# A change to a kernel

A Trainium2 kernel in raw Bass. Each change is traced through the code before it is run; then its result is given, and at the end why.

## The inputs

From the reference program:

~~~python
D_MODEL = 1024
BATCH = 1
SEQ = 512
DEPTH = 1
N_META = 16
ATT_HEADS = 8
ATT_HEAD_DIM = D_MODEL // 16
ATT_WIDTH = ATT_HEADS * ATT_HEAD_DIM
KV_LATENT = D_MODEL // 8
IDX_HEADS = 4
IDX_DIM = D_MODEL // 16
TOPK_MAX = 256
Q_BLOCK = 128
ML_HEADS = 4
ML_V_DIM = D_MODEL // 8
ML_QK_DIM = ML_V_DIM // 2
ML_WIDTH = ML_HEADS * ML_V_DIM
ML_CHUNK = 64
CONV_WIDTH = 4
GATE_SOFTCAP = 15.0
M_INIT = -1e30
D_FF = ((8 * D_MODEL // 3 + 255) // 256) * 256
LN_EPS = 1e-5
IN_SIZES = (ATT_WIDTH, KV_LATENT, IDX_HEADS * IDX_DIM, IDX_DIM, IDX_HEADS,
            2 * ML_HEADS * ML_QK_DIM, ML_WIDTH, ML_WIDTH, ML_HEADS, ML_HEADS)
D_IN = sum(IN_SIZES)
kernel_name = "hymba_dsa_mlstm_macaron_deepnorm"
_drawn_inputs = setup_inputs
def setup_inputs(seed: int = 0) -> dict:
    key = jax.random.key(seed)
    ks = jax.random.split(key, 24)
    beta = (8 * DEPTH) ** -0.25
    f32 = jnp.float32
    def nrm(k, shape, scale):
        return jax.random.normal(k, shape, f32) * scale
    return {
        "x": nrm(ks[0], (BATCH, SEQ, D_MODEL), 1.0),
        "meta_tokens": nrm(ks[1], (N_META, D_MODEL), 1.0),
        "ln1_g": 1.0 + nrm(ks[2], (DEPTH, D_MODEL), 0.02),
        "ln1_b": nrm(ks[3], (DEPTH, D_MODEL), 0.02),
        "ffn1_w_gate": nrm(ks[4], (DEPTH, D_MODEL, D_FF), D_MODEL ** -0.5),
        "ffn1_w_up": nrm(ks[5], (DEPTH, D_MODEL, D_FF), D_MODEL ** -0.5),
        "ffn1_w_down": nrm(ks[6], (DEPTH, D_FF, D_MODEL), D_FF ** -0.5 * beta),
        "w_in": nrm(ks[7], (DEPTH, D_MODEL, D_IN), D_MODEL ** -0.5),
        "w_uk": nrm(ks[8], (DEPTH, ATT_HEADS, ATT_HEAD_DIM, KV_LATENT), ATT_HEAD_DIM ** -0.5),
        "w_uv": nrm(ks[9], (DEPTH, ATT_HEADS, KV_LATENT, ATT_HEAD_DIM), KV_LATENT ** -0.5),
        "kv_norm_g": 1.0 + nrm(ks[10], (DEPTH, KV_LATENT), 0.02),
        "conv_w": nrm(ks[11], (DEPTH, CONV_WIDTH, 2 * ML_HEADS * ML_QK_DIM), CONV_WIDTH ** -0.5),
        "b_igate": nrm(ks[12], (DEPTH, ML_HEADS), 0.1),
        "b_fgate": jnp.linspace(3.0, 6.0, ML_HEADS, dtype=f32)[None, :] + nrm(ks[13], (DEPTH, ML_HEADS), 0.1),
        "ml_norm_g": 1.0 + nrm(ks[14], (DEPTH, ML_WIDTH), 0.02),
        "w_out": nrm(ks[15], (DEPTH, D_MODEL, D_MODEL), D_MODEL ** -0.5 * beta),
        "ln2_g": 1.0 + nrm(ks[16], (DEPTH, D_MODEL), 0.02),
        "ln2_b": nrm(ks[17], (DEPTH, D_MODEL), 0.02),
        "ffn2_w_gate": nrm(ks[18], (DEPTH, D_MODEL, D_FF), D_MODEL ** -0.5),
        "ffn2_w_up": nrm(ks[19], (DEPTH, D_MODEL, D_FF), D_MODEL ** -0.5),
        "ffn2_w_down": nrm(ks[20], (DEPTH, D_FF, D_MODEL), D_FF ** -0.5 * beta),
        "ln3_g": 1.0 + nrm(ks[21], (DEPTH, D_MODEL), 0.02),
        "ln3_b": nrm(ks[22], (DEPTH, D_MODEL), 0.02),
    }
def setup_inputs(seed=0):
    import zlib
    import numpy as np
    out = dict(_drawn_inputs(seed))
    spreads = {}
    factors = {'kv_norm_g': 8.0,
     'b_igate': 64.0,
     'ml_norm_g': 44.838,
     'ln2_g': 2.832,
     'ln2_b': 2.835,
     'ln3_g': 7.568,
     'ln3_b': 7.78}
    for name, (base, spread) in spreads.items():
        noise = np.random.default_rng([zlib.crc32(name.encode()), seed]).standard_normal(out[name].shape)
        drawn = base * np.exp(spread * noise) if base else spread * noise
        out[name] = __import__('jax').numpy.asarray(drawn.astype(out[name].dtype))
    for name, factor in factors.items():
        out[name] = (out[name] * factor).astype(out[name].dtype)
    return out
~~~

## The kernel

This version passes the check below. Parts that the changes do not touch are left out, as marked.

~~~python
from contextlib import ExitStack
import numpy as np
import concourse.bass as bass
from concourse import mybir
F32 = mybir.dt.float32
F32R = mybir.dt.float32r
ALU = mybir.AluOpType
ACT = mybir.ActivationFunctionType
AX = mybir.AxisListType
P = 128
D = 1024
KT = D // P
N_META = 16
SEQ = 512
T = N_META + SEQ
# ... lines 16 to 20 left out
TOPK = min(256, SEQ // 4)
# ... lines 22 to 56 left out
def build(nc, a, out):
    ctx = ExitStack()
    with ctx:
        def sb(name, shape, dt=F32, scope=ctx):
            return scope.enter_context(nc.sbuf_tensor(name, shape, dt))
        def sem(name):
            return ctx.enter_context(nc.semaphore(name))
        ps = ctx.enter_context(nc.psum_tensor("ps", [P, 8, 512], F32))
# ... lines 65 to 70 left out
        sil = sb("sil", [P, 2, T])
        ht = sb("ht", [P, 2, T])
        ident = sb("ident", [P, P])
# ... lines 74 to 83 left out
        def moving(v, p):
            if p == 0:
                return [(e, HT, v[:, e * HT:(e + 1) * HT]) for e in range(2)]
            return [(0, SEQ, v[:, N_META:T])]
# ... lines 88 to 92 left out
        with ExitStack() as s:
            xin = sb("xin", [P, NT, D], F32, s)
# ... lines 95 to 97 left out
        with ExitStack() as s:
# ... lines 99 to 109 left out
            sc = sb("sc", [P, sum(END[1:])], F32, s)
            rows = sb("rows", [P, 2, T], F32, s)
            kvg = sb("kvg", [P, LAT], F32, s)
            bg = sb("bg", [P, 8], F32, s)
            wi = sb("wi", [P, NT, IDX_H], F32, s)
            gate = sb("gate", [P, NT, 8], F32, s)
            gate2 = sb("gate2", [P, NT, 4], F32, s)
            tok = sb("tok", [P, NT, 12], F32, s)
            top8 = sb("top8", [P, 2, 8], F32, s)
            keep8 = sb("keep8", [P, 2, 8], F32, s)
            crms = sb("crms", [P, 2, NT], F32, s)
            smax = sb("smax", [P, NT, ATT_H], F32, s)
            nmax = sb("nmax", [P, NT, ATT_H], F32, s)
            rsum = sb("rsum", [P, NT, ATT_H], F32, s)
            rinv = sb("rinv", [P, NT, ATT_H], F32, s)
            bst = sb("bst", [P, ML_H * 4, 6], F32, s)
            mv = sb("mv", [P, ML_H * 4, 2], F32, s)
            mls = sb("mls", [P, 3, ML_H * 4], F32, s)
# ... lines 128 to 137 stand in the diff
        TP0 = [0]
        for G in range(GROUPS):
            TP0.append(TP0[-1] + G // 2 + 2)
        sel = wt_flat[:, 0:4 * P]
        selp = wt_flat[:, 4 * P:6 * P]
        esp = wt_flat[:, 6 * P:6 * P + 2 * SEQ].rearrange("p (c q) -> p c q", c=2)
        qs = wt_flat[:, 6 * P + 2 * SEQ:6 * P + 4 * SEQ].rearrange("p (c q) -> p c q", c=2)
        st = wt_flat[:, 6 * P + 4 * SEQ:6 * P + 4 * SEQ + 8 * VW].rearrange("p (j c v) -> p j c v", j=4, c=2)
        qi_flat = qi[:, :, :].rearrange("p c t -> p (c t)")
        wts = qi_flat[:, 0:4 * SEQ].rearrange("p (j g q) -> p j g q", j=4, g=ML_H)
        place = (0, 2, 1, 3)
        kw = sil[:, :, :].rearrange("p e t -> p (e t)")[:, 0:1024].rearrange("p (i f) -> p i f", i=4)
        e_arg, k_arg = sil[0:4, 0, :], sil[0:4, 1, :]
        up = upad[:, :].rearrange("p (c t) -> p c t", c=4)
        nums = upad[:, 0:ML_H * 4 * VW].rearrange("p (h j v) -> p h j v", h=ML_H, j=4)
        pbuf = [qi[:, :, :], upad[:, 0:4 * T].rearrange("p (h t) -> p h t", h=4)]
        pt_flat = v1[:, :, :, :].rearrange("p j h v -> p (j h v)")
# ... lines 155 to 197 left out
        dv = sem("dv")
# ... lines 199 to 239 left out
        ql_ready = sem("ql_ready")
        s_done = sem("s_done")
        s_masked = sem("s_masked")
        nmax_ready = sem("nmax_ready")
        p_ready = sem("p_ready")
        pt_turned = sem("pt_turned")
        pt_even = sem("pt_even")
        pt_odd = sem("pt_odd")
        pv_step = sem("pv_step")
        ol_ready = sem("ol_ready")
        y_done = sem("y_done")
        y_ready = sem("y_ready")
        yt_turned = sem("yt_turned")
        ya_hi = sem("ya_hi")
        ya_lo = sem("ya_lo")
        gb_in = sem("gb_in")
        z_turned = sem("z_turned")
        bst3_done = sem("bst3_done")
# ... lines 258 to 269 stand in the diff
        def landed(u, s, late):
            return 16 * u + (32 - 16 * s + (16 if late and s else 0))
        def filled(eng, use):
            if use % 2 == 0:
                eng.wait_ge(half_done, use // 2 + 1)
            else:
                eng.wait_ge(w_used, MIX0 + use // 2 + 1)
        def keys(r, n, b):
            return ps[0:r, b, 0:n] if n <= 512 else ps[0:r, b:b + 2, 0:n // 2]
        def like_keys(v, n):
            return v if n <= 512 else halves(v)
        def kview(w):
            return w[0].rearrange("(k p) n -> p k n", p=P)
        def slot3(t, s, n):
            return t[:, s, 0:(UW // n if n != P else UW // P) * n].rearrange("p (k n) -> p k n", n=n)
        @block.sync
        def _(sp):
            w_in = kview(a["w_in"])
            w_out = kview(a["w_out"])
            def load_inputs(c):
                w = slice(c * (D // 2), (c + 1) * (D // 2))
                sp.dma_start(xin[0:N_META, 0, w], a["meta_tokens"][:, w]).then_inc(rows_in[c], 16)
                sp.dma_start(xin[:, 1:NT, w], a["x"][0].rearrange("(j p) d -> p j d", p=P)[:, :, w]).then_inc(rows_in[c], 16)
            def slot_free(u, first):
                if not first:
                    sp.wait_ge(w_lo, u - 1)
            def load_gate_up(p, s, f, u, first=False):
# ... lines 297 to 299 left out
                if first and s == 0:
                    load_inputs(0)
                    sp.dma_start(dst[:, 0], g[:, :, bass.ts(f, P)]).then_inc(gate0_in, 16)
                    for k0 in (0, 4):
                        sp.dma_start(dst[:, 1, k0:k0 + 4], v[:, k0:k0 + 4, bass.ts(f, P)]).then_inc(raw_in[s], 16)
                    return
                sp.dma_start(dst[:, 0], g[:, :, bass.ts(f, P)]).then_inc(raw_in[s], 16)
                sp.dma_start(dst[:, 1], v[:, :, bass.ts(f, P)]).then_inc(raw_in[s], 16)
            def load_down(p, half, m, u):
                slot_free(u, False)
                w = kview(a[f"ffn{p // 2 + 1}_w_down"])
                dst = wraw[:, half, 0:DOWN_W].rearrange("p (k n) -> p k n", n=P)
                for k0, k1 in ((0, 6), (6, HALF_FT)):
                    sp.dma_start(dst[:, k0:k1, :],
                                 w[:, half * HALF_FT + k0:half * HALF_FT + k1, bass.ts(m, P)]).then_inc(raw_in[half], 16)
            def ffn(p):
                u0 = UNIT0[p]
                for s in range(2):
                    load_gate_up(p, s, s, u0 + s, first=(p == 0))
                    if p == 0 and s == 0:
                        load_inputs(1)
                if p == 0:
                    load_vectors()
                with sp.Fori(1, FT // 2) as i:
                    for s in range(2):
                        load_gate_up(p, s, 2 * i + s, 2 * i + (u0 + s))
                for half in range(2):
# ... lines 327 to 334 stand in the diff
            def mixer():
                for n in range(MIX_UNITS):
                    u = MIX0 + n
                    s = u % 2
                    slot_free(u, False)
                    dst = slot3(wraw, s, 256)
                    if n == 1:
                        sp.dma_start(dst[:, :, 0:LAT], w_in[:, :, C_CKV:C_CKV + LAT]).then_inc(raw_in[s], 16)
                        sp.dma_start(dst[:, :, LAT:S_IF], w_in[:, :, C_KI:C_KI + S_IF - LAT]).then_inc(raw_in[s], 16)
                        sp.dma_start(dst[:, :, S_IF:256], w_in[:, :, C_IF:C_IF + 8]).then_inc(raw_in[s], 16)
                        continue
                    if n == 3:
                        load_mixer_params()
                    if n < N_PROJ:
                        c0 = {0: C_QI, 2: C_QA, 3: C_QA + 256, 4: C_QK, 5: C_QK + 256, 6: C_V, 7: C_V + 256,
                              8: C_O, 9: C_O + 256}[n]
                        src = w_in[:, :, c0:c0 + 256]
                    else:
                        src = w_out[:, :, (n - N_PROJ) * 256:(n - N_PROJ + 1) * 256]
                    for k0 in (0, 4):
                        sp.dma_start(dst[:, k0:k0 + 4, :], src[:, k0:k0 + 4, :]).then_inc(raw_in[s], 16)
            def load_mixer_params():
                sp.wait_ge(w_used, FFN_UNITS)
                sp.dma_start(wuk[:, :, :], a["w_uk"][0].rearrange("(q two) d c -> (two d) q c", two=2)).then_inc(par_in, 16)
                sp.dma_start(wuv[:, :, :], a["w_uv"][0].rearrange("h c d -> c h d")).then_inc(par_in, 16)
                sp.dma_start(kvg[:, :], a["kv_norm_g"].broadcast_to([P, LAT])).then_inc(par_in, 16)
                sp.dma_start(bg[:, 0:4], a["b_igate"].broadcast_to([P, 4])).then_inc(par_in, 16)
                sp.dma_start(bg[:, 4:8], a["b_fgate"].broadcast_to([P, 4])).then_inc(par_in, 16)
            def load_vectors():
                r = 0
                for name in ("ln1_g", "ln1_b", "ln2_g", "ln2_b"):
                    sp.dma_start(vrows[r:r + KT, :], a[name].rearrange("o (k p) -> (o k) p", p=P)).then_inc(vrows_in, 16)
                    r += KT
                sp.dma_start(vrows[V_MLG:V_CONV, :], a["ml_norm_g"].rearrange("o (k p) -> (o k) p", p=P)).then_inc(vrows_in, 16)
                sp.dma_start(vrows[V_CONV:NV, :], a["conv_w"].rearrange("o j (c p) -> (o j c) p", p=P)).then_inc(vrows_in, 16)
            ffn(0)
# ... lines 371 to 380 stand in the diff
        @block.gpsimd
        def _(pool):
            n_pl = [0]
            def link(ins):
                n_pl[0] += 1
                ins.then_inc(pl, 1)
                pool.wait_ge(pl, n_pl[0])
            def constants():
                link(pool.memset(ident[:, :], 0.0))
                pool.affine_select(out=ident[:, :], in_=ident[:, :], compare_op=ALU.not_equal, fill=1.0,
                                   base=0, pattern=[[-1, P]], channel_multiplier=1).then_inc(const_ready, 1)
                pool.memset(mean_w[:, :], 1.0 / D).then_inc(const_ready, 1)
            def x_lo(k, hi_sem, n, done, p):
                pool.wait_ge(hi_sem, n)
                pool.tensor_tensor(flat(xl[:, k, :], p), flat(x[:, k, :], p), flat(xh[:, k, :], p).bitcast(F32), ALU.subtract)\
                    .then_inc(done, 1)
            def sums(p):
# ... lines 398 to 408 left out
                def add(m, sq_slot, n):
                    pool.wait_ge(s["z_done"], n)
                    pool.tensor_tensor(zs, zs, flat(x[:, m, :], p), ALU.add).then_inc(s["zsum_done"], 1)
                    pool.wait_ge(s["sq_done"], n)
                    pool.tensor_tensor(ss, ss, flat(sil[:, sq_slot, :], p), ALU.add).then_inc(s["sums_done"], 1)
                    pool.wait_ge(s["zsum_done"], n)
                    pool.wait_ge(s["sums_done"], n + 2)
                if p != 1:
                    with pool.Fori(0, KT // 2 - 1) as i:
                        for e in range(2):
                            add(2 * i + e, e, 2 * i + (e + 1))
                    add(KT - 2, 0, KT - 1)
                    return
                for m in range(KT - 1):
                    add(m, m % 2, m + 1)
# ... lines 424 to 426 left out
            def mix_lo(n):
                u = MIX0 + n
                pool.wait_ge(w_hi, u + 1)
                pool.tensor_tensor(wlo[:, u % 2, :], wraw[:, u % 2, :], whi[:, u % 2, :].bitcast(F32), ALU.subtract)\
                    .then_inc(w_lo, 1)
            def mixer():
# ... lines 433 to 474 left out
                mix_lo(8)
                decay_mask(2)
                decay_mask(3)
                mix_lo(9)
                causal_mask(3)
                mix_lo(N_PROJ)
                causal_mask(NT - 1)
                for h in range(ML_H):
                    pool.wait_ge(yml_hi, h + 1)
                    pool.tensor_tensor(xl[:, 4 + h, N_META:T], yml(h), xh[:, 4 + h, N_META:T].bitcast(F32),
                                       ALU.subtract)\
                        .then_inc(yml_lo, 1)
                mix_lo(N_PROJ + 1)
            constants()
            for k in range(KT):
                x_lo(k, xin_hi, k + 1, x_split, 0)
            sums(0)
# ... lines 492 to 502 stand in the diff
            def link(ins):
                n_ac[0] += 1
                ins.then_inc(ac, 1)
                act.wait_ge(ac, n_ac[0])
            def hi(u, s, width, late, first=False):
                act.wait_ge(raw_in[s], landed(u, s, late))
                if not first:
                    act.wait_ge(w_used, u - 1)
                act.activation(whi[:, s, 0:width], wraw[:, s, 0:width], ACT.Copy).then_inc(w_hi, 1)
            def input_hi():
                for k in range(KT):
                    if k == 1:
                        act.wait_ge(gate0_in, 16)
                        act.activation(whi[:, 0, 0:HALF_W], wraw[:, 0, 0:HALF_W], ACT.Copy).then_inc(gate0_hi, 1)
                    if k == KT // 2:
                        act.wait_ge(raw_in[0], 32)
                        act.activation(whi[:, 0, HALF_W:UW], wraw[:, 0, HALF_W:UW], ACT.Copy).then_inc(w_hi, 1)
# ... lines 520 to 522 left out
                    act.activation(xh[:, k, :], x[:, k, :], ACT.Copy).then_inc(xin_hi, 1)
            def ffn(p):
                s, u0, late = F[p], UNIT0[p], p > 0
                def hidden(f, e, first):
# ... lines 527 to 529 left out
                    act.activation(cols(sil[:, e, :], p), bank(4 * e, p), ACT.Silu).then_inc(s["silu_done"], 1)
                    act.wait_ge(s["mul_done"], f + 1)
                    act.activation(flat(hh[:, f, :], p), flat(ht[:, e, :], p), ACT.Copy).then_inc(s["hh_done"], 1)
# ... lines 533 to 564 left out
            def copy_rows(m, e):
                act.wait_ge(z_turned, m + 1)
                act.activation(zrow[:, :, bass.ts(m, P)], ps[:, 4 + e, :].rearrange("p (j c) -> p j c", j=4), ACT.Copy)\
                    .then_inc(z_copied, 1)
            def square(p, m, e):
# ... lines 570 to 572 left out
                act.activation(flat(sil[:, e, :], p), flat(x[:, m, :], p), ACT.Square).then_inc(s["sq_done"], 1)
            def norm(p):
                s = F[p]
                act.wait_ge(s["stats_done"], 1)
                act.activation(cols(sil[:, 0, :], p), bank(4, p), ACT.Square).then_inc(s["mu2_done"], 1)
                act.wait_ge(s["varc_done"], 1)
                act.activation(flat(sil[:, 1, :], p), flat(sil[:, 0, :], p), ACT.Sqrt).then_inc(s["sd_done"], 1)
                for k in range(KT):
# ... lines 581 to 585 left out
                    act.activation(flat(xh[:, k, :], p), xk, ACT.Identity, bias=b, scale=g).then_inc(s["hi_done"], 1)
                    act.activation(xk, xk, ACT.Identity, bias=b, scale=g).then_inc(s["aff_done"], 1)
            def proj_out(n, src, dst, func=ACT.Copy):
                filled(act, n)
                act.activation(dst, src, func).then_inc(proj_evac, 1)
            def mixer():
# ... lines 592 to 594 left out
                for n, (j0, j1) in ((2, (0, 4)), (3, (4, 5))):
# ... lines 596 to 598 left out
                    act.activation(halves(dst) if n == 2 else dst, src, ACT.Copy).then_inc(proj_evac, 1)
# ... lines 600 to 602 left out
                for c in range(2):
                    act.wait_ge(ki_turned, c + 1)
                    r = slice(64 * c, 64 * c + 64)
                    act.activation(kit[r, 0:END[3]], ps[r, 4 + 2 * c, 0:END[3]], ACT.Copy)
                    act.activation(kit[r, END[3]:T], ps[r, 5 + 2 * c, 0:P], ACT.Copy).then_inc(ki_ready, 1)
                proj_out(4, ps[:, 0, :], qa[:, 0, N_META:T])
                for k in range(4 * (NT - 1)):
# ... lines 610 to 614 left out
                    dst = like_keys(sil[0:ROWS[j], k % 2, 0:END[j]], END[j])
                    act.activation(dst, src, ACT.Relu).then_inc(relu_done, 1)
                act.wait_ge(gate_in, 1)
                link(act.activation(gate[:, :, :], gate[:, :, :], ACT.Tanh, scale=1.0 / SOFTCAP))
                link(act.activation(gate2[:, :, :], gate[:, :, 4:8], ACT.Exp, scale=-SOFTCAP))
# ... lines 620 to 622 left out
                act.activation(ct[:, 0:END[3]], ps[:, 4, 0:END[3]], ACT.Copy)
                act.activation(ct[:, END[3]:T], ps[:, 5, 0:P], ACT.Copy).then_inc(ct_ready, 1)
# ... lines 625 to 650 left out
                def copy_num(j):
                    for c, b in ((0, 4), (1, 7)):
                        act.wait_ge(num_done, 2 * (j - 1) + c + 1)
                        act.activation(nums[:, c::2, j - 1, :], ps[:, b, 0:2 * VW].rearrange("p (h v) -> p h v", h=2),
                                       ACT.Copy).then_inc(num_copied, 1)
# ... lines 656 to 658 left out
                act.activation(tok[:, :, 0:4], tt[:, :, 0:4], ACT.Copy)
# ... lines 660 to 684 left out
                for h in range(ATT_H):
# ... lines 686 to 688 left out
                    act.activation(ql[:, h, N_META:T], ps[:, 4 + h % 4, :], ACT.Copy).then_inc(ql_ready, 1)
# ... lines 690 to 699 left out
            def mlstm_hi(h):
                act.wait_ge(yml_ready, h + 1)
                act.activation(xh[:, 4 + h, N_META:T], yml(h), ACT.Copy).then_inc(yml_hi, 1)
            def attention():
                def exps(G, qs):
                    j, g = 1 + G // 2, G % 2
                    n = END[j]
                    for q in qs:
# ... lines 708 to 714 left out
                        act.activation(pbuf[G % 2][:, q, 0:n], sil[:, k % 2, 0:n], ACT.Exp,
                                       bias=nmax[:, j, h:h + 1], scale=ATT_SCALE,
                                       accum_out=rsum[:, j, h:h + 1]).then_inc(p_ready, 1)
                def copy_odd(G, tiles):
                    for i in tiles:
                        t = TP0[G] + i
                        if t % 2 == 1:
# ... lines 722 to 724 left out
                            act.activation(pt_flat[0:ROWS[i], 512:1024], ps[0:ROWS[i], 1, :], ACT.Copy)\
                                .then_inc(pt_odd, 1)
                late = None
                for G in range(GROUPS + 1):
# ... lines 729 to 739 left out
                    if G >= 1:
# ... lines 741 to 744 left out
                            act.wait_ge(y_done, j - 1)
                        act.activation(olt[g], ps[:, 3, :], ACT.Copy).then_inc(ol_ready, 1)
                        if late is not None:
                            att_hi(late)
                            late = None
                        if g == 1:
                            late = j
                att_hi(NT - 1)
            def att_hi(j):
                act.wait_ge(yt_turned, j)
                act.activation(xh[:, 0:4, START[j]:END[j]], ps[:, 2, :].rearrange("p (c r) -> p c r", c=4),
                               ACT.Copy).then_inc(ya_hi, 1)
            input_hi()
            ffn(0)
            norm(0)
            mixer()
            norm(1)
# ... lines 762 to 771 stand in the diff
                w_h, w_l = whi[:, s, col:col + P], wlo[:, s, col:col + P]
                a_h, a_l = data
                for n, (w, v) in enumerate(((w_h, a_h), (w_l, a_h), (w_h, a_l))):
                    if n in passes:
                        for e, width, mov in moving(v[:, k, :], p):
                            mm = pe.matmul(ps[:, b + e, 0:width], w, mov, start=(first and n == 0), stop=(last and n == 2))
                return mm
            X = (xh, xl)
            def turn(k):
                b = 4 + 2 * (k % 2)
                if k >= 2:
                    pe.wait_ge(x_copied, k - 1)
                if k % 4 == 0:
                    pe.wait_ge(rows_in[k // 4], 16 * 2)
                for j in range(NT):
                    dst = ps[:, b, START[j]:END[j]] if j < 4 else ps[:, b + 1, 0:P]
                    tp = pe.transpose(dst, xin[0:ROWS[j], j, k * P:(k + 1) * P], ident[0:ROWS[j], 0:ROWS[j]])
                tp.then_inc(x_turned, 1)
            def ffn(p):
# ... lines 791 to 821 left out
                def gate_up(f, u, e):
                    pe.wait_ge(w_lo, u + 1)
                    if not isinstance(f, int):
# ... lines 825 to 833 left out
                def down(m, b, u):
                    for half in range(2):
                        pe.wait_ge(w_lo, u + (half + 1))
                        for k in range(HALF_FT):
                            kk = half * HALF_FT + k
                            if isinstance(m, int) and m == 0 and kk == FT - 1:
# ... lines 840 to 842 left out
                        if p == 2 and half == 0 and not (isinstance(m, int) and m == 0):
                            turn_z(m - 1, 5 - b // 2, m)
                def turn_z(m, b, n):
                    pe.wait_ge(s["z_done"], n)
                    if not (isinstance(m, int) and m == 0):
                        pe.wait_ge(z_copied, m)
                    for j in range(4):
                        mm = pe.transpose(ps[:, b, j * P:(j + 1) * P], ht[:, b - 4, START[j + 1]:END[j + 1]], ident[:, :])
# ... lines 851 to 855 left out
                if p == 0:
                    pe.wait_ge(vrows_in, 16 * 6)
                    pe.transpose(ps[:, 7, 0:NV], vrows[:, :], ident[0:NV, 0:NV]).then_inc(vec_turned, 1)
# ... lines 859 to 867 left out
            def stats(p):
# ... lines 869 to 875 left out
                for b, v, done in ((4, x[:, KT - 1, :], "z_done"), (6, sil[:, (KT - 1) % 2, :], "sq_done")):
# ... lines 877 to 885 left out
            def by_token(dst, j, w_h, w_l):
                for k in range(KT):
                    t0 = START[j]
                    v_h, v_l = xh[:, k, t0:t0 + P], xl[:, k, t0:t0 + P]
                    for n, (v, w) in enumerate(((v_h, w_h(k)), (v_l, w_h(k)), (v_h, w_l(k)))):
# ... lines 891 to 911 left out
            def mixer():
# ... lines 913 to 928 left out
                for c in range(2):
                    for j in range(NT):
                        b, o = (4 + 2 * c, START[j]) if j < 4 else (5 + 2 * c, 0)
                        c0 = S_KI - 64 * c
                        mm = pe.transpose(ps[:, b, o:o + ROWS[j]], cs[0:ROWS[j], j, c0:c0 + P], ident[0:ROWS[j], 0:ROWS[j]])
# ... lines 934 to 959 left out
                for j in range(NT):
                    dst = ps[:, 4, START[j]:END[j]] if j < 4 else ps[:, 5, 0:P]
                    mm = pe.transpose(dst, cmat[0:ROWS[j], j, :], ident[0:ROWS[j], 0:ROWS[j]])
                mm.then_inc(ct_turned, 1)
                pe.wait_ge(gate_act, 1)
                def turn_rows(src, b):
                    for j in range(NT):
                        dst = ps[0:4, b, START[j]:END[j]] if j < 4 else ps[0:4, b + 1, 0:P]
                        mm = pe.transpose(dst, src[0:ROWS[j], j, 0:4], ident[0:ROWS[j], 0:ROWS[j]])
# ... lines 969 to 976 left out
                for j in range(NT):
                    for c, src in ((0, ig_row), (4, b_row), (8, k_arg)):
                        mm = pe.transpose(ps[:, 6, 12 * j + c:12 * j + c + 4], src[:, START[j]:START[j] + P], ident[0:4, 0:4])
# ... lines 980 to 1042 left out
            def turn_keys():
                pe.wait_ge(esp_ready, 2)
                pe.wait_ge(qk_ready, 4)
                for i in range(4):
                    for c in range(2):
                        o = (i % 2) * 256 + c * P
                        mm = pe.transpose(ps[0:ROWS[i], 4 + 3 * (i // 2), o:o + P], qk[:, 2 + c, START[i]:END[i]], ident[:, :])
# ... lines 1050 to 1101 left out
            def turn_mlstm(heads):
                pe.wait_ge(proj_evac, 2 * N_PROJ)
                for h in heads:
                    pe.wait_ge(hn_ready, h + 1)
                    for j in range(4):
                        mm = pe.transpose(ps[:, h, j * P:(j + 1) * P], nums[:, h, j, 0:ML_DV], ident[:, :])
                    mm.then_inc(hn_turned, 1)
            def attention():
# ... lines 1110 to 1122 left out
                def turn(G, i):
# ... lines 1124 to 1128 left out
                    for q in range(4):
                        mm = pe.transpose(ps[0:ROWS[i], t % 2, q * P:(q + 1) * P], pbuf[G % 2][:, q, START[i]:END[i]],
                                          ident[:, :])
# ... lines 1132 to 1147 left out
                def turn_y(j):
                    pe.wait_ge(y_ready, j)
                    for c in range(4):
                        mm = pe.transpose(ps[:, 2, c * P:(c + 1) * P], yatt[:, c * P:(c + 1) * P], ident[:, :])
# ... lines 1152 to 1166 left out
                            if G >= 1:
                                turn(G - 1, 0)
                                turn(G - 1, 1)
                    if G >= 1:
                        if G == 1:
                            pe.wait_ge(yml_ready, ML_H)
                        for i in range(last_tile + 1):
                            if 2 <= i + 1 <= last_tile:
                                turn(G - 1, i + 1)
                            weigh(G - 1, i)
                        if late is not None:
                            turn_y(late)
                        late = last_tile if (G - 1) % 2 else None
                pe.wait_ge(yml_lo, ML_H)
                pe.wait_ge(s_masked, ATT_H * (NT - 1))
                out_product(N_PROJ, 0, MLSTM_K, True)
                project(late)
# ... lines 1184 to 1189 stand in the diff
            mixer()
# ... lines 1191 to 1196 stand in the diff
            def link(ins):
                n_dv[0] += 1
                ins.then_inc(dv, 1)
                dve.wait_ge(dv, n_dv[0])
            def lo(u, s, width):
                dve.wait_ge(w_hi, u + 1)
                dve.tensor_tensor(wlo[:, s, 0:width], wraw[:, s, 0:width], whi[:, s, 0:width].bitcast(F32), ALU.subtract)\
                    .then_inc(w_lo, 1)
            def inputs():
                for k in range(KT):
                    b = 4 + 2 * (k % 2)
                    if k in (3, 4):
                        w = slice(0, HALF_W) if k == 3 else slice(HALF_W, UW)
                        dve.wait_ge(gate0_hi if k == 3 else w_hi, 1)
                        dve.tensor_tensor(wlo[:, 0, w], wraw[:, 0, w], whi[:, 0, w].bitcast(F32), ALU.subtract)\
                            .then_inc(gate0_lo if k == 3 else w_lo, 1)
                    dve.wait_ge(x_turned, k + 1)
                    dve.tensor_copy(x[:, k, 0:END[3]], ps[:, b, 0:END[3]])
                    dve.tensor_copy(x[:, k, END[3]:T], ps[:, b + 1, 0:P]).then_inc(x_copied, 1)
            def residual(p, m, b, c):
# ... lines 1217 to 1221 left out
                if p == 2 and not (isinstance(m, int) and m < 2):
                    dve.wait_ge(z_turned, m - 1)
                dve.scalar_tensor_tensor(ht[:, b // 2, N_META:T] if p == 2 else z, bank(b, p), c, z, ALU.mult, ALU.add)\
                    .then_inc(F[p]["z_done"], 1)
            def ffn(p):
                s, u0 = F[p], UNIT0[p]
                def hidden(f, e):
                    dve.wait_ge(w_used, f + (u0 + 1))
                    dve.wait_ge(s["silu_done"], f + 1)
                    dve.tensor_tensor(cols(ht[:, e, :], p), bank(4 * e + 2, p), cols(sil[:, e, :], p), ALU.mult)\
                        .then_inc(s["mul_done"], 1)
                    dve.wait_ge(s["hh_done"], f + 1)
                    dve.tensor_tensor(flat(hl[:, f, :], p), flat(ht[:, e, :], p), flat(hh[:, f, :], p).bitcast(F32), ALU.subtract)\
# ... lines 1235 to 1261 left out
                        m = 2 * i + e
                        residual(p, m, 2 * e, 0.5 / ALPHA)
                        if p == 2:
                            row_stats(m - 1)
                        lo(2 * m + (u0 + FT + 3), 1, DOWN_W)
                        lo(2 * m + (u0 + FT + 4), 0, DOWN_W)
                residual(p, KT - 2, 0, 0.5 / ALPHA)
                if p == 2:
                    row_stats(KT - 3)
                lo(u0 + FT + 15, 1, DOWN_W)
                if p == 0:
                    lo(MIX0, 0, UW)
                else:
                    row_stats(KT - 2)
                residual(p, KT - 1, 2, 0.5 / ALPHA)
                if p == 2:
                    row_stats(KT - 1)
            def row_stats(m):
# ... lines 1280 to 1309 stand in the diff
                def centre(k):
                    z = cols(x[:, k, :], p)
                    dve.tensor_tensor(z, z, bank(4, p), ALU.subtract).then_inc(s["sub_done"], 1)
                var = flat(sil[:, 0, :], p)
                dve.wait_ge(s["stats_done"], 2)
                dve.wait_ge(s["mu2_done"], 1)
                dve.tensor_tensor(cols(sil[:, 0, :], p), bank(6, p), cols(sil[:, 0, :], p), ALU.subtract).then_inc(s["var_done"], 1)
                dve.wait_ge(s["var_done"], 1)
                dve.tensor_scalar(var, var, eps, eps, ALU.add, ALU.max).then_inc(s["varc_done"], 1)
                centre(0)
                centre(1)
                dve.wait_ge(s["sd_done"], 1)
                dve.reciprocal(var, flat(sil[:, 1, :], p)).then_inc(s["rstd_done"], 1)
                dve.wait_ge(s["rstd_done"], 1)
                for k in range(KT):
                    if 2 <= k + 1 < KT:
                        centre(k + 1)
                    dve.wait_ge(s["sub_done"], k + 1)
                    dve.tensor_tensor(flat(x[:, k, :], p), flat(x[:, k, :], p), var, ALU.mult).then_inc(s["norm_done"], 1)
            def index_scores():
                dve.wait_ge(proj_evac, 4)
                link(dve.tensor_scalar(wi[:, :, :], cs[:, :, S_WI:S_WI + 4], IDX_SCALE, None, ALU.mult))
                dve.wait_ge(par_in, 16 * 5)
                dve.tensor_tensor(gate[:, :, :], cs[:, :, S_IF:S_IF + 8], bg[:, :].unsqueeze(1).broadcast_to([P, NT, 8]), ALU.add)\
                    .then_inc(gate_in, 1)
                sq = qk_flat[:, 0:NT * LAT].rearrange("p (j c) -> p j c", j=NT)
                link(dve.tensor_tensor(sq, cmat, cmat, ALU.mult))
                link(dve.tensor_reduce(crms[:, 0, :], sq, AX.X, ALU.add))
                dve.tensor_scalar(crms[:, 0, :], crms[:, 0, :], 1.0 / LAT, EPS, ALU.mult, ALU.add).then_inc(c_ms, 1)
# ... lines 1339 to 1341 left out
                link(dve.tensor_tensor(cmat, cmat, crms[:, 0, :].unsqueeze(2).broadcast_to([P, NT, LAT]), ALU.mult))
                dve.tensor_tensor(cmat, cmat, kvg[:, :].unsqueeze(1).broadcast_to([P, NT, LAT]), ALU.mult).then_inc(c_ready, 1)
                for k in range(4 * (NT - 1)):
# ... lines 1345 to 1347 left out
                    src = sil[:, k % 2, 0:END[j]]
                    if h == 0:
                        dve.tensor_scalar(dst, src, wi[:, j, 0:1], None, ALU.mult).then_inc(acc_done, 1)
                    else:
                        dve.wait_ge(acc_done, k)
                        dve.scalar_tensor_tensor(dst, src, wi[:, j, h:h + 1], dst, ALU.mult, ALU.add).then_inc(acc_done, 1)
            def drop_lowest():
                w = sc[:, SC_OFF[1]:SC_OFF[1] + END[1]]
                back = sil[:, 0, 0:END[1]]
                dve.wait_ge(idx_masked, 1)
                dve.wait_ge(keep_ready, 1)
                link(dve.tensor_scalar(back, w[:, ::-1], -1.0, None, ALU.mult))
# ... lines 1360 to 1363 left out
                dve.tensor_scalar(w, back[:, ::-1], (MASKED + TAKEN) / 2, UNPICKED, ALU.is_lt, ALU.mult).then_inc(bias_ready, 1)
            def select(j, r0=0, r1=TOPK // 8):
# ... lines 1366 to 1370 left out
                if r1 == TOPK // 8:
                    dve.tensor_scalar(w, w, (MASKED + TAKEN) / 2, UNPICKED, ALU.is_gt, ALU.mult).then_inc(bias_ready, 1)
            def gate_rows():
                link(dve.memset(m_row, 0.0))
                def fetch(row, b, c):
                    dve.tensor_scalar(row[:, 0:END[3]], ps[0:4, b, 0:END[3]], c, None, ALU.mult)
                    return dve.tensor_scalar(row[:, END[3]:T], ps[0:4, b + 1, 0:P], c, None, ALU.mult)
# ... lines 1378 to 1381 left out
                link(dve.tensor_tensor_scan(b_row, lf_row, m_row, 0.0, ALU.add, ALU.add))
                link(dve.tensor_tensor(ig_row, ig_row, b_row, ALU.subtract))
                link(dve.tensor_tensor_scan(m_row, ig_row, ig_row, -1.0e30, ALU.max, ALU.max))
                link(dve.tensor_scalar(lf_row, m_row, -1.0, None, ALU.mult))
                for j in range(1, NT):
                    dve.tensor_scalar(e_arg[:, START[j]:END[j]], lf_row[:, START[j]:END[j]], m_row[:, START[j] - 1:START[j]],
                                      None, ALU.add)
                for j in range(NT):
                    dve.tensor_scalar(k_arg[:, START[j]:END[j]], ig_row[:, START[j]:END[j]], lf_row[:, END[j] - 1:END[j]],
                                      None, ALU.add)
                dve.scalar_tensor_tensor(b_row, b_row, -1.0, m_row, ALU.mult, ALU.subtract).then_inc(row_ready, 1)
            def convolve(tiles):
                for c in tiles:
                    dve.wait_ge(proj_evac, 8 + c + 1)
                    for t in range(CONV):
                        tap = vec[:, V_CONV + 4 * t + c:V_CONV + 4 * t + c + 1]
                        src = up[:, c, t:t + T]
                        if t == 0:
                            ins = dve.tensor_scalar(qk[:, c, :], src, tap, None, ALU.mult)
                        else:
                            ins = dve.scalar_tensor_tensor(qk[:, c, :], src, tap, qk[:, c, :], ALU.mult, ALU.add)
# ... lines 1403 to 1405 left out
            def arguments(h):
                dve.wait_ge(nm_spread, h + 1)
                for j in range(1, NT):
                    dve.tensor_scalar(wts[:, j - 1, place[h], :], ps[:, 5 + h % 2, (j - 1) * P:j * P], tok[:, j, h:h + 1],
                                      0.0, ALU.add, ALU.min).then_inc(arg_done, 1)
            def decayed_queries():
                dve.wait_ge(esp_ready, 2)
                for c in range(2):
                    dve.wait_ge(qk_ready, c + 1)
                    dve.tensor_tensor(qs[:, c, :], qk[:, c, N_META:T], esp[:, c, :], ALU.mult).then_inc(qs_ready, 1)
            def decayed_keys():
                for i in range(4):
# ... lines 1418 to 1420 left out
                    dve.scalar_tensor_tensor(kw[0:R, i, :].rearrange("p (h d) -> p h d", h=ML_H),
                                             kt.rearrange("p (h d) -> p h d", h=ML_H), K_SCALE,
                                             tok[0:R, i, 8:12].unsqueeze(2).broadcast_to([R, ML_H, 64]),
                                             ALU.mult, ALU.mult).then_inc(kw_ready, 1)
            def states():
# ... lines 1426 to 1428 left out
                for j in range(1, 4):
                    for c in range(2):
                        b, o = (4 + 3 * c, j * VW) if j < 3 else (3, c * VW)
                        e = END[j] - 1 - N_META
                        ins = dve.scalar_tensor_tensor(st[:, j, c, :], st[:, j - 1, c, :], esp[:, c, e:e + 1],
                                                       ps[:, b, o:o + VW], ALU.mult, ALU.add)
# ... lines 1435 to 1437 left out
            def mlstm():
                def weights(j):
# ... lines 1440 to 1443 left out
                    dve.scalar_tensor_tensor(d, ps[:, 5:7, 0:2 * P], K_SCALE, d, ALU.mult, ALU.mult).then_inc(wt_ready, 1)
# ... lines 1445 to 1450 left out
            def mlstm_norm(j0, j1):
                for j in range(j0, j1):
                    dve.wait_ge(num_copied, 2 * (j + 1))
                    for h in range(ML_H):
                        dve.bn_stats(bst[:, h * 4 + j, :], nums[:, h, j, 0:ML_DV]).then_inc(dv, 1)
                        n_dv[0] += 1
                dve.wait_ge(dv, n_dv[0])
                for h in range(ML_H):
                    for j in range(j0, j1):
                        dve.bn_aggr(mv[:, h * 4 + j, :], bst[:, h * 4 + j, :]).then_inc(dv, 1)
                        n_dv[0] += 1
                dve.wait_ge(dv, n_dv[0])
# ... lines 1463 to 1465 left out
                link(dve.scalar_tensor_tensor(hj(mls[:, 0, :]), den, -1.0, den, ALU.mult, ALU.max))
                link(dve.tensor_tensor(hj(mls[:, 0, :]), hj(mls[:, 0, :]), em, ALU.max))
                link(dve.reciprocal(hj(mls[:, 1, :]), hj(mls[:, 0, :])))
                link(dve.tensor_tensor(hj(mls[:, 0, :]), hj(mls[:, 1, :]), hj(mls[:, 1, :]), ALU.mult))
                link(dve.tensor_tensor(hj(mls[:, 0, :]), hj(mls[:, 0, :]), hj(mv[:, :, 1]), ALU.mult))
                dve.tensor_scalar(hj(mls[:, 0, :]), hj(mls[:, 0, :]), EPS, None, ALU.add).then_inc(ml_var, 1)
                dve.wait_ge(ml_sd, 1 if j0 == 0 else 2)
                link(dve.reciprocal(hj(mls[:, 2, :]), hj(mls[:, 0, :])))
                link(dve.tensor_tensor(hj(mls[:, 2, :]), hj(mls[:, 2, :]), hj(mls[:, 1, :]), ALU.mult))
            def normed_mlstm(heads, j0, j1):
                for h in heads:
                    for j in range(j0, j1):
                        q = h * 4 + j
                        v = nums[:, h, j, 0:ML_DV]
                        ins = dve.tensor_scalar(v, v, mv[:, q, 0:1], mls[:, 2, q:q + 1], ALU.subtract, ALU.mult)
                    if j1 == 4:
                        ins.then_inc(hn_ready, 1)
            def gated_mlstm(heads):
                for h in heads:
                    dve.wait_ge(hn_turned, h + 1)
                    g = vec[:, V_MLG + h:V_MLG + h + 1]
                    dve.scalar_tensor_tensor(yml(h), ps[:, h, :], g, sg[:, h, N_META:T], ALU.mult, ALU.mult)\
                        .then_inc(yml_ready, 1)
            def attention():
                def masked(k):
# ... lines 1491 to 1497 left out
                    dst, msk = (like_keys(v, n) for v in (sil[:, k % 2, 0:n], sc[:, SC_OFF[j]:SC_OFF[j] + n]))
                    dve.tensor_tensor_reduce(dst, keys(P, n, 4 + 2 * (k % 2)), msk, 1.0, -3.0e38, ALU.add, ALU.max,
                                             smax[:, j, h:h + 1]).then_inc(s_masked, 1)
                    dve.wait_ge(s_masked, k + 1)
                    dve.tensor_scalar(nmax[:, j, h:h + 1], smax[:, j, h:h + 1], -ATT_SCALE, None, ALU.mult)\
                        .then_inc(nmax_ready, 1)
                def normalise(j):
# ... lines 1505 to 1509 left out
                    dve.tensor_tensor(yatt.rearrange("p (h d) -> p h d", h=ATT_H),
                                      ps[:, 2, :].rearrange("p (h d) -> p h d", h=ATT_H),
                                      rinv[:, j, :].unsqueeze(2).broadcast_to([P, ATT_H, ATT_D]), ALU.mult).then_inc(y_ready, 1)
                def att_lo(j):
                    dve.wait_ge(ya_hi, j)
                    dve.tensor_tensor(xl[:, 0:4, START[j]:END[j]], ps[:, 2, :].rearrange("p (c r) -> p c r", c=4),
                                      xh[:, 0:4, START[j]:END[j]].bitcast(F32), ALU.subtract).then_inc(ya_lo, 1)
# ... lines 1517 to 1578 left out
_INS = ["x", "meta_tokens", "ln1_g", "ln1_b", "ffn1_w_gate", "ffn1_w_up", "ffn1_w_down", "w_in", "w_uk", "w_uv",
        "kv_norm_g", "conv_w", "b_igate", "b_fgate", "ml_norm_g", "w_out", "ln2_g", "ln2_b",
        "ffn2_w_gate", "ffn2_w_up", "ffn2_w_down", "ln3_g", "ln3_b"]
def kernel(**inputs):
# ... lines 1583 to 1590 left out
    out = nc.dram_tensor("out_0", (1, SEQ, D), F32, kind="ExternalOutput").ap()
# ... lines 1592 to 1594 left out
~~~

## The check

Each version is built for the chip and then run in the instruction-level simulator with its race detector on. The run must end, and the outputs must be finite and agree with the reference within bounds. A version can fail by a data race, a semaphore race, a deadlock, NaN or inf, wrong values, a read of memory that it has not written, or a refusal by the build. The simulator fills memory that was never written with NaN and refuses most reads of bytes that still belong to an earlier tile.

## Change 1, to the kernel above

~~~diff
--- before.py
+++ after.py
@@ -128,10 +128,13 @@
         split_scope.close()
         with ExitStack() as s:
             zrow = sb("zrow", [P, 4, D], F32, s)
-            gb = sb("gb", [P, 2, D], F32, s)
+            gain = sb("gain", [P, D], F32, s)
+            gain_bias = sb("gain_bias", [2, D], F32, s)
         bst3 = sil[:, 0, 0:4 * KT * 6].rearrange("p (j n) -> p j n", j=4)
         mv3 = sil[:, 0, 192:200].rearrange("p (j n) -> p j n", j=4)
         sd3, rstd3 = sil[:, 0, 200:204], sil[:, 0, 204:208]
+        offset = sil[:, 0, 208:216].rearrange("p (j n) -> p j n", j=4)
+        offset_rows = sil[0:2, 1, 0:SEQ]
         SC_OFF = [None] + [sum(END[1:j]) for j in range(1, NT)]
         kit = qi[:, 2, :]
         wt_flat = ql[:, :, :].rearrange("p h t -> p (h t)")
@@ -258,12 +261,12 @@
         z_copied = sem("z_copied")
         var3_done = sem("var3_done")
         sd3_done = sem("sd3_done")
-        centred = sem("centred")
-        scaled = sem("scaled")
-        out_dve = sem("out_dve")
-        out_pool = sem("out_pool")
+        offset_ready = sem("offset_ready")
+        offset_turned = sem("offset_turned")
+        offset_copied = sem("offset_copied")
+        affine_ready = sem("affine_ready")
+        out_done = sem("out_done")
         stored = sem("stored")
-        POOL_HALVES = (1, 3, 5)
         def half_row(v, q):
             return v[:, q // 2, (q % 2) * 512:(q % 2 + 1) * 512]
         block = ctx.enter_context(nc.Block())
@@ -327,8 +330,9 @@
                     load_down(p, half, 0, u0 + FT + half)
                 if p == 2:
                     sp.wait_ge(w_used, u0 + FT)
-                    sp.dma_start(gb[:, 0, :], a["ln3_g"].broadcast_to([P, D])).then_inc(gb_in, 16)
-                    sp.dma_start(gb[:, 1, :], a["ln3_b"].broadcast_to([P, D])).then_inc(gb_in, 16)
+                    sp.dma_start(gain[:, :], a["ln3_g"].broadcast_to([P, D])).then_inc(gb_in, 16)
+                    sp.dma_start(gain_bias[0:1, :], a["ln3_g"]).then_inc(gb_in, 16)
+                    sp.dma_start(gain_bias[1:2, :], a["ln3_b"]).then_inc(gb_in, 16)
                 with sp.Fori(1, KT) as m:
                     for half in range(2):
                         load_down(p, half, m, 2 * m + (u0 + FT + half))
@@ -371,10 +375,7 @@
             mixer()
             ffn(2)
             for q in range(8):
-                if q in POOL_HALVES:
-                    sp.wait_ge(out_pool, POOL_HALVES.index(q) + 1)
-                else:
-                    sp.wait_ge(out_dve, q + 1 - sum(i < q for i in POOL_HALVES))
+                sp.wait_ge(out_done, q + 1)
                 sp.dma_start(out[0, (q // 2) * P:(q // 2 + 1) * P, (q % 2) * 512:(q % 2 + 1) * 512], half_row(zrow, q))\
                     .then_inc(stored, 16)
             sp.wait_ge(stored, 8 * 16)
@@ -492,11 +493,6 @@
             mixer()
             sums(1)
             norm_lo(1)
-            for i, q in enumerate(POOL_HALVES):
-                pool.wait_ge(scaled, i + 1)
-                if i == 0:
-                    pool.wait_ge(gb_in, 32)
-                pool.tensor_tensor(half_row(zrow, q), half_row(zrow, q), gb[:, 1, 512:1024], ALU.add).then_inc(out_pool, 1)
         @block.scalar
         def _(act):
             n_ac = [0]
@@ -762,10 +758,8 @@
             ffn(2)
             act.wait_ge(var3_done, 1)
             act.activation(sd3, mv3[:, :, 1], ACT.Sqrt).then_inc(sd3_done, 1)
-            for i, q in enumerate(POOL_HALVES):
-                act.wait_ge(centred, q + 1)
-                act.activation(half_row(zrow, q), half_row(zrow, q), ACT.Copy, scale=rstd3[:, q // 2:q // 2 + 1])\
-                    .then_inc(scaled, 1)
+            act.wait_ge(offset_turned, 1)
+            act.activation(offset_rows, ps[0:2, 6, :], ACT.Copy).then_inc(offset_copied, 1)
         @block.tensor
         def _(pe):
             def split_product(s, col, k, b, first, last, data, p=0, passes=(0, 1, 2)):
@@ -1184,6 +1178,17 @@
                 out_product(N_PROJ, 1, MLSTM_K, True)
                 turn_y(late)
                 out_product(N_PROJ + 1, 0, MLSTM_K, True)
+            def affine_rows():
+                pe.wait_ge(gb_in, 16 * 3)
+                pe.wait_ge(z_copied, KT)
+                pe.wait_ge(offset_ready, 1)
+                for j in range(4):
+                    mm = pe.transpose(ps[0:2, 6, j * P:(j + 1) * P], offset[:, j, :], ident[:, :])
+                mm.then_inc(offset_turned, 1)
+                pe.wait_ge(offset_copied, 1)
+                for q in range(8):
+                    pe.matmul(ps[:, (q + 7) % 8, :], offset_rows[:, (q // 2) * P:(q // 2 + 1) * P],
+                              gain_bias[:, (q % 2) * 512:(q % 2 + 1) * 512], start=True, stop=True).then_inc(affine_ready, 1)
             ffn(0)
             stats(0)
             keep_warm(WARM_NORM)
@@ -1191,6 +1196,7 @@
             stats(1)
             keep_warm(WARM_NORM)
             ffn(2)
+            affine_rows()
         @block.vector
         def _(dve):
             n_dv = [0]
@@ -1280,30 +1286,31 @@
                 dve.wait_ge(z_copied, m + 1)
                 for j in range(4):
                     dve.bn_stats(bst3[:, j, bass.ts(m, 6)], zrow[:, j, bass.ts(m, P)]).then_inc(bst3_done, 1)
+                if not (isinstance(m, int) and m == KT - 1):
+                    scale_rows(m)
+            def scale_rows(m):
+                dve.wait_ge(gb_in, 16 * 3)
+                dve.wait_ge(bst3_done, 4 * m + 4)
+                v = zrow[:, :, bass.ts(m, P)]
+                dve.tensor_tensor(v, v, gain[:, bass.ts(m, P)].unsqueeze(1).broadcast_to([P, 4, P]), ALU.mult)\
+                    .then_inc(dv, 1)
             def norm_rows():
                 dve.wait_ge(bst3_done, 4 * KT)
                 for j in range(4):
                     ins = dve.bn_aggr(mv3[:, j, :], bst3[:, j, :])
                 link(ins)
                 dve.tensor_scalar(mv3[:, :, 1], mv3[:, :, 1], EPS / ALPHA ** 2, None, ALU.add).then_inc(var3_done, 1)
-                dve.wait_ge(gb_in, 32)
-                def centre(q):
-                    v = half_row(zrow, q)
-                    dve.scalar_tensor_tensor(v, v, mv3[:, q // 2, 0:1], gb[:, 0, (q % 2) * 512:(q % 2 + 1) * 512],
-                                             ALU.subtract, ALU.mult).then_inc(centred, 1)
-                def finish(q):
-                    dve.wait_ge(centred, q + 1)
-                    v = half_row(zrow, q)
-                    dve.scalar_tensor_tensor(v, v, rstd3[:, q // 2:q // 2 + 1], gb[:, 1, (q % 2) * 512:(q % 2 + 1) * 512],
-                                             ALU.mult, ALU.add).then_inc(out_dve, 1)
-                centre(0)
+                scale_rows(KT - 1)
+                n_dv[0] += KT
+                dve.memset(offset[:, :, 1], 1.0)
                 dve.wait_ge(sd3_done, 1)
                 link(dve.reciprocal(rstd3, sd3))
-                for q in range(1, 8):
-                    centre(q)
-                    if q - 1 not in POOL_HALVES:
-                        finish(q - 1)
-                finish(7)
+                dve.scalar_tensor_tensor(offset[:, :, 0], mv3[:, :, 0], -1.0, rstd3, ALU.mult, ALU.mult).then_inc(offset_ready, 1)
+                for q in range(8):
+                    dve.wait_ge(affine_ready, q + 1)
+                    v = half_row(zrow, q)
+                    dve.scalar_tensor_tensor(v, v, rstd3[:, q // 2:q // 2 + 1], ps[:, (q + 7) % 8, :], ALU.mult, ALU.add)\
+                        .then_inc(out_done, 1)
             def norm(p):
                 s = F[p]
                 eps = EPS / ALPHA ** 2
~~~

### Trace

1. Hunks in order.
 - Allocation: `gb` [P,2,D] becomes `gain` [P,D] plus `gain_bias` [2,D]. `offset` takes `sil[:, 0, 208:216]`; `offset_rows` takes `sil[0:2, 1, 0:SEQ]`.
 - Semaphores: `centred`, `scaled`, `out_dve`, `out_pool` go; `offset_ready`, `offset_turned`, `offset_copied`, `affine_ready`, `out_done` come.
 - SP: three parameter loads on `gb_in` (total 48); stores wait on `out_done`.
 - Pool: bias adds removed.
 - ACT: scaling copies removed; one copy of `ps[0:2, 6, :]` added.
 - PE: new `affine_rows`, with four transposes into bank 6 and eight matmuls into banks 7,0,1,...,6.
 - DVE: `scale_rows` added, incrementing `dv`; `norm_rows` rewritten.

2. Space. `gb` cost 2·1024·4 = 8192 bytes per partition. `gain` costs 4096, and `gain_bias` 4096 (two partitions still reserve the bytes on all). The total is unchanged. `offset` occupies words 208..215, next to `rstd3` at 204..207 and clear of `bst3` at 0..191. No overlap appears.

3. Parameter loads. Is every gain byte written before its first read? `gain[:, :]` is filled by broadcast, and `gain_bias[0:1]` and `[1:2]` by one DMA each. The readers wait for `gb_in` 16*3 = 48: DVE in `scale_rows`, PE in `affine_rows`. Three increments of 16 reach 48 only when all have landed, so the partial-count warning of the Trainium skill's DMA page does not bite. SP issues these loads after `w_used` reaches u0+FT and before the `Fori(1, KT)` down loads. DVE's first `scale_rows` therefore waits on something SP does not owe to DVE's later work: no cycle.

4. `scale_rows` against the statistics. For m=0, `bn_stats` reads `zrow[:, j, 0:128]` four times, `bst3_done` reaches 4, and the wait is 4*0+4 = 4. For m=3 it is 16; for m=7 it is 32. The in-place multiply follows the reads of its own columns, and ACT's `copy_rows` for later m writes other columns. The statistics see the unscaled z, as required.

5. The `dv` count. Let N be `n_dv[0]`, and the value of `dv`, before the final down phase. `scale_rows` does `.then_inc(dv, 1)` without changing `n_dv[0]`. The printed `row_stats` calls it for m=0..6, so `dv` heads to N+7. For m=7, `row_stats` skips it. Then `norm_rows` runs:
 - `dve.wait_ge(bst3_done, 4 * KT)` waits for 32;
 - four `bn_aggr` write `mv3[:, j, :]`;
 - `link(ins)` sets `n_dv[0]` to N+1, gives the last `bn_aggr` one increment, and waits for `dv >= N+1`.

 The correction `n_dv[0] += KT` stands further down, after `scale_rows(KT - 1)`. Does the `link` wait still mean that the last `bn_aggr` has ended? The (N+1)th increment is that of `scale_rows(0)`, made six column blocks earlier. The last `bn_aggr` supplies the (N+8)th. So the wait is satisfied without it.

6. What follows that wait. The next instruction is `dve.tensor_scalar(mv3[:, :, 1], mv3[:, :, 1], EPS / ALPHA ** 2, ...)`, reading and writing four words that the `bn_aggr` instructions write. The only other wait nearby, `bst3_done` at 32, is for `bn_stats` and stands before the aggregates. Could queue order on DVE suffice? The Trainium skill's VectorE page states that the pipeline drain does not make a same-engine read-after-write safe without a semaphore, with small per-partition statistics measured stale. Nothing orders these two, so this is a read-after-write and write-after-write race on `mv3`, in SBUF, on every schedule.

7. Is it instead a semaphore race? All `dv` increments come from DVE's one FIFO queue, so which increment brings the value to N+1 is fixed. It is simply the wrong one. The defect shows as unordered accesses to `mv3`, not as competing increments.

8. The later count. After `scale_rows(7)`, `n_dv[0]` becomes N+1+8 = N+9. `link(dve.reciprocal(rstd3, sd3))` makes it N+10, and total increments are 8 + 1 + 1 = N+10. That wait is exact and covers all `zrow` scaling, the `memset` of `offset[:, :, 1]` in front of it in the FIFO, and `rstd3`. Only the first `link` is miscounted.

9. `affine_rows`. PE waits `z_copied` at KT = 8, so ACT has finished with banks 4 and 5; each z turned came from a finished residual, which closes DVE's reads of banks 0 and 2. `offset_ready` precedes the transposes into `ps[0:2, 6, :]`. ACT copies after `offset_turned`, and PE resumes after `offset_copied`; bank 6 is rewritten only at q=7. Shapes: `offset_rows` gives [2,128], `gain_bias` [2,512], output one 2 KiB bank, `start=True` each. DVE reads bank (q+7)%8 after `affine_ready` q+1 while PE writes another bank. This is legal.

10. Result algebra. z·g·rstd + (−mean·rstd)·g + 1·b equals the affine layer norm. The stores wait for `out_done` q+1, and eight increments are made. The removed Pool and ACT waits protected only the removed steps. No deadlock is found.

11. Ranking. The single fault found is the `link` after `bn_aggr`, whose wait was already met by the uncounted `scale_rows` increments. It leaves `mv3` written by `bn_aggr` and read by `tensor_scalar` with no order. It is present on every run, ahead of any later output, so a detector report of a data race is expected first. The remaining doubt is whether the detector regards adjacent DVE instructions as ordered; the kernel's repeated links argue that it does not.

Verdict before the run: it fails with a data race (chance of passing: 6 in 100).

### Result

The version failed with a data race.

~~~text
RaceCondition: Single-core race (core 0)
READ(sil) without proper synchronization with prior op WRITE(sil) which is DVE instruction #678, but this READ is only synchronized with DVE instructions through #677.
Prior Instruction I-5967 : DVE BNStatsAggregate wait:S[bst3_done]>=32 out=[dt.float32@sil_set+192:[[1056, 128], [1, 2]]] in=[dt.float32@sil_set:[[1056, 128], [1, 48]]] 
Current Instruction I-5972 : DVE TensorScalarPtr wait:S[dv]>=184 out=[dt.float32@sil_set+193:[[1056, 128], [2, 4]]] in=[dt.float32@sil_set+193:[[1056, 128], [2, 4]], 0.000007071067811865476] op0=AluOpType.add reverse0=False op1=AluOpType.bypass reverse1=False apply_transpose=False is_tensor_scalar_addr=False is_scalar_tensor_tensor=False is_tensor_tensor_scan=False negate_second_output=False  update:S[var3_done]++1
~~~

## Trying a fix

Step 5 of the trace found this fault. `S[dv]>=184` is its N+1, so N is 183. The WRITE(sil) is the `bn_aggr` at word 192, and the READ is the `tensor_scalar` that updates `var3_done` at word 193, inside `mv3`. The seven earlier increments must enter `n_dv[0]` before `link(ins)`.

~~~diff
--- before.py
+++ after.py
@@ -1299,8 +1299,9 @@
                 for j in range(4):
                     ins = dve.bn_aggr(mv3[:, j, :], bst3[:, j, :])
+                n_dv[0] += KT - 1
                 link(ins)
                 dve.tensor_scalar(mv3[:, :, 1], mv3[:, :, 1], EPS / ALPHA ** 2, None, ALU.add).then_inc(var3_done, 1)
                 scale_rows(KT - 1)
-                n_dv[0] += KT
+                n_dv[0] += 1
                 dve.memset(offset[:, :, 1], 1.0)
                 dve.wait_ge(sd3_done, 1)
~~~

The wait after the aggregates becomes N+8 = 191, reached only by the increment of the last `bn_aggr`. Adding one after `scale_rows(KT - 1)` keeps the reciprocal's wait at N+10 = 193, equal to the increments issued, so no deadlock follows. No space changes. The remaining risk is a fault in the new PE and ACT path, which the first stop hid; its printed waits and bank uses appear closed, so a pass is likely. Chance of passing: 87 in 100.

The patched version passed the check.

The pass bears out the count: the wait after the aggregates is met by the last `bn_aggr` alone. The patched version was not run on a chip. The patch cures the fault and gives up neither overlap nor any part of the change. "must enter `n_dv[0]`" is too strong: a semaphore of its own for `scale_rows` would also keep `dv` exact.

## Why change 1 failed

The deciding rule comes from the code: a `link` wait proves its instruction finished only if every earlier `dv` increment is counted. Before the change this `link(ins)` held because nothing uncounted raised `dv`.

A chip can be exposed too: the Trainium skill's VectorE page also reports that one intervening Vector instruction removed the stale read in the cases measured, so the danger lies with the last `bn_aggr`, directly in front, more than with the reported first.

The trace in hindsight. Steps 5 and 6 decided it: step 5 names the increment that meets the wait, and step 6 the two accesses left unordered.

Step 5 has one wrong number: "made six column blocks earlier". After `scale_rows(0)`, `row_stats` still runs m = 1 to 7, seven blocks.

Step 8's sum holds, and the patched version leaves that wait at the same value. The result settles step 11's doubt: the checker does not treat consecutive DVE instructions as ordered. The new bank, `offset` and `gain_bias` accesses of steps 2, 3 and 9 stand in the patched version as well. The trace named no second fault, and the run of the patched version showed none.

To carry over. When a new instruction increments a semaphore whose waits follow a running count kept in the builder, check that the count is raised before the next wait is emitted; otherwise an earlier increment meets that wait in place of its own instruction.
